# A change to a kernel

A Trainium2 kernel in Tile. Each change is traced through the code before it is run; then its result is given, and at the end why.

## The inputs

From the reference program:

~~~python
D_MODEL = 2048
BATCH = 1
SEQ = 256
DEPTH = 1
HEAD_DIM = 128
ROPE_DIM = HEAD_DIM // 4
ROPE_THETA = 500000.0
BLK = 128
RMS_EPS = 1e-6
DIL_GROUPS = ((128, 1), (512, 4), (2048, 16))
N_DIL_GROUPS = len(DIL_GROUPS)
DIL_HEADS = 4
DIL_WIDTH = N_DIL_GROUPS * DIL_HEADS * HEAD_DIM
DIL_OUT = DIL_HEADS * HEAD_DIM
DIFF_HEADS = 4
DIFF_QK = DIFF_HEADS * 2 * HEAD_DIM
DIFF_OUT = DIFF_HEADS * 2 * HEAD_DIM
IN_SPLITS = (DIL_WIDTH, DIL_WIDTH, DIL_WIDTH, DIFF_QK, DIFF_QK, DIFF_OUT, D_MODEL, D_MODEL)
D_IN = sum(IN_SPLITS)
D_FF = 5632
kernel_name = 'hybrid_dilated_diff_macaron_layer'
_drawn_inputs = setup_inputs
def setup_inputs(seed: int = 0) -> dict:
    key = jax.random.key(seed)
    ks = jax.random.split(key, 32)
    f32 = jnp.float32
    def dense(k, fan_in, fan_out):
        return jax.random.normal(k, (DEPTH, fan_in, fan_out), f32) * fan_in ** -0.5
    def gain(k, n):
        return 1.0 + 0.02 * jax.random.normal(k, (DEPTH, n), f32)
    def small(k, n):
        return 0.1 * jax.random.normal(k, (DEPTH, n), f32)
    x = jax.random.normal(ks[0], (BATCH, SEQ, D_MODEL), f32)
    positions = (jnp.arange(SEQ, dtype=jnp.int32)[None, :]
                 + jax.random.randint(ks[1], (BATCH, 1), 0, 1024, dtype=jnp.int32))
    return {
        'x': x,
        'positions': positions,
        'ffn1_norm': gain(ks[2], D_MODEL),
        'ffn1_w_gate': dense(ks[3], D_MODEL, D_FF),
        'ffn1_w_up': dense(ks[4], D_MODEL, D_FF),
        'ffn1_w_down': dense(ks[5], D_FF, D_MODEL),
        'mix_norm': gain(ks[6], D_MODEL),
        'w_in': dense(ks[7], D_MODEL, D_IN),
        'dil_q_norm': gain(ks[8], HEAD_DIM),
        'dil_k_norm': gain(ks[9], HEAD_DIM),
        'diff_q_norm': gain(ks[10], HEAD_DIM),
        'diff_k_norm': gain(ks[11], HEAD_DIM),
        'diff_lq1': small(ks[12], HEAD_DIM),
        'diff_lk1': small(ks[13], HEAD_DIM),
        'diff_lq2': small(ks[14], HEAD_DIM),
        'diff_lk2': small(ks[15], HEAD_DIM),
        'diff_subln': gain(ks[16], 2 * HEAD_DIM),
        'w_dil_branch': dense(ks[17], DIL_OUT, D_MODEL),
        'w_diff_branch': dense(ks[18], DIFF_OUT, D_MODEL),
        'w_out': dense(ks[19], D_MODEL, D_MODEL),
        'ffn2_norm': gain(ks[20], D_MODEL),
        'ffn2_w_gate': dense(ks[21], D_MODEL, D_FF),
        'ffn2_w_up': dense(ks[22], D_MODEL, D_FF),
        'ffn2_w_down': dense(ks[23], D_FF, D_MODEL),
    }
def setup_inputs(seed=0):
    import zlib
    import numpy as np
    out = dict(_drawn_inputs(seed))
    spreads = {}
    factors = {'ffn1_norm': 5.712,
     'mix_norm': 4.023,
     'dil_q_norm': 30.072,
     'dil_k_norm': 29.239,
     'diff_q_norm': 6.834,
     'diff_k_norm': 7.088,
     'diff_subln': 49.703,
     'ffn2_norm': 25.91}
    for name, (base, spread) in spreads.items():
        noise = np.random.default_rng([zlib.crc32(name.encode()), seed]).standard_normal(out[name].shape)
        drawn = base * np.exp(spread * noise) if base else spread * noise
        out[name] = jnp.asarray(drawn.astype(out[name].dtype))
    for name, factor in factors.items():
        out[name] = (out[name] * factor).astype(out[name].dtype)
    return out
~~~

## The kernel

This version passes the check below.

~~~python
import heapq
import itertools
import math
from contextlib import ExitStack
import concourse.bass as bass
import concourse.tile as tile
from concourse import mybir
from concourse.masks import make_identity
from concourse._compat import with_exitstack
F32 = mybir.dt.float32
F32R = mybir.dt.float32r
I32 = mybir.dt.int32
AF = mybir.ActivationFunctionType
ALU = mybir.AluOpType
AX = mybir.AxisListType
PSUM = bass.MemoryType.PSUM
P = 128
NT = 2
S = P * NT
D = 2048
KD = D // P
FF = 5632
KF = FF // P
CH = 512
LEAD = 56
BLOCK_WAIT = 8
GRP = 2
RAW_BUFS = 4
SPL_BUFS = 5
FFN_SPL = 0
FFN_RAW = 2
WINO = (3, 5)
WINO_DOWN = (3, 6)
HALVES = (6, 5)
DIL_G, DIL_H = 3, 4
DIFF_H = 4
ROPE = 32
EPS = 1e-6
SCALE = P ** -0.5
NEG = -1.0e30
LAM_INIT = 0.8 - 0.6 * math.exp(0.0)
INV_FREQ = [float.fromhex(s) for s in (
    '0x1.0p+0', '0x1.c2ef76p-2', '0x1.8d275ep-3', '0x1.5dc95ap-4', '0x1.341190p-5', '0x1.0f5386p-6',
    '0x1.ddee9cp-8', '0x1.a4ee40p-9', '0x1.72ba44p-10', '0x1.46831ap-11', '0x1.1f91f0p-12',
    '0x1.fa8b84p-14', '0x1.be2188p-15', '0x1.88ec22p-16', '0x1.5a0f4ep-17', '0x1.30c94ep-18')]
TWO_PI = (6.25, 17.0 / 512.0, -19.0 * 2.0 ** -20)
TWO_PI_REST = 2.0 * math.pi - sum(TWO_PI)
MAGIC = 12582912.0
@with_exitstack
def hybrid_layer_kernel(ctx: ExitStack, tc: tile.TileContext, a: dict, out: bass.AP):
    nc = tc.nc
    const = ctx.enter_context(tc.tile_pool(name="const", bufs=1))
    small = ctx.enter_context(tc.tile_pool(name="small", bufs=4))
    wraw = ctx.enter_context(tc.tile_pool(name="wraw", bufs=RAW_BUFS))
    wspl = ctx.enter_context(tc.tile_pool(name="wspl", bufs=SPL_BUFS))
    work = ctx.enter_context(tc.tile_pool(name="work", bufs=1))
    dram = ctx.enter_context(tc.tile_pool(name="dram", bufs=2, space=bass.MemoryType.DRAM))
    ps_mm = ctx.enter_context(tc.tile_pool(name="ps_mm", bufs=4, space=PSUM))
    ps_tr = ctx.enter_context(tc.tile_pool(name="ps_tr", bufs=2, space=PSUM))
    ps_s = ctx.enter_context(tc.tile_pool(name="ps_s", bufs=1, space=PSUM))
    groups = 0
    last_hi = last_lo = None
    later = []
    serial = itertools.count()
    def defer(wait, fn):
        heapq.heappush(later, (groups + wait, next(serial), fn))
    def tick():
        nonlocal groups
        groups += 1
        while later and later[0][0] <= groups:
            heapq.heappop(later)[2]()
    def flush():
        while later:
            heapq.heappop(later)[2]()
    more_spl = []
    more_raw = []
    spl_turn, raw_turn = itertools.count(), itertools.count()
    def raw_tile():
        pool = wraw
        if more_raw and next(raw_turn) % (RAW_BUFS + FFN_RAW) >= RAW_BUFS:
            pool = more_raw[0]
        return pool.tile([P, GRP, CH], F32, name="raw")
    def split_tiles():
        pool = wspl
        if more_spl and next(spl_turn) % (SPL_BUFS + FFN_SPL) >= SPL_BUFS:
            pool = more_spl[0]
        return pool.tile([P, GRP, CH], F32R, name="w_hi"), pool.tile([P, GRP, CH], F32R, name="w_lo")
    def parts(src, n=GRP):
        nonlocal last_hi, last_lo
        hi, lo = split_tiles()
        last_hi = nc.scalar.activation(hi[:, :n], src, AF.Copy)
        last_lo = nc.vector.tensor_tensor(lo[:, :n], src, hi[:, :n].bitcast(F32), op=ALU.subtract)
        return hi, lo
    def weight_groups(w, n0, nk):
        nonlocal last_hi, last_lo
        for k0 in range(0, nk, GRP):
            raw = raw_tile()
            hi, lo = split_tiles()
            step = 1 if groups == 0 else GRP
            for g in range(0, GRP, step):
                ks = slice(g, g + step)
                nc.sync.dma_start(raw[:, ks], w[(k0 + g) * P:(k0 + g + step) * P, n0:n0 + CH]
                                  .rearrange("(k p) n -> p k n", p=P))
                last_hi = nc.scalar.activation(hi[:, ks], raw[:, ks], AF.Copy)
                last_lo = nc.vector.tensor_tensor(lo[:, ks], raw[:, ks], hi[:, ks].bitcast(F32), op=ALU.subtract)
            yield k0, hi, lo
    def linear(w, n0, xh, xl, nk, ahead=None):
        ps = [ps_mm.tile([P, CH], F32, name="mm") for _ in range(NT)]
        for k0, hi, lo in weight_groups(w, n0, nk):
            if ahead is not None and k0:
                ahead(k0 // GRP)
            for kk in range(GRP):
                k = k0 + kk
                if ahead is not None and k == 1:
                    ahead(0)
                for t in range(NT):
                    sl = slice(t * P, (t + 1) * P)
                    nc.tensor.matmul(ps[t], xh[:, k, sl], hi[:, kk], start=k == 0, stop=False)
                    nc.tensor.matmul(ps[t], xh[:, k, sl], lo[:, kk], start=False, stop=False)
                    nc.tensor.matmul(ps[t], xl[:, k, sl], hi[:, kk], start=False, stop=k == nk - 1)
            tick()
        return ps
    def three(ps, xs, ws, start, stop):
        (h, l), (wh, wl) = xs, ws
        nc.tensor.matmul(ps, h, wh, start=start, stop=False)
        nc.tensor.matmul(ps, h, wl, start=False, stop=False)
        nc.tensor.matmul(ps, l, wh, start=False, stop=stop)
    def sums_of_x(pool, pairs, xh, xl, name):
        sx = {}
        for u in pairs:
            f = raw_tile()
            x, sm = f[:, 0].rearrange("p (k s) -> p k s", s=S), f[:, 1].rearrange("p (i m) -> p i m", m=P)
            nc.vector.tensor_tensor(x, xh[:, 2 * u:2 * u + 2].bitcast(F32), xl[:, 2 * u:2 * u + 2].bitcast(F32),
                                    op=ALU.add)
            a00, a01, a10, a11 = x[:, 0, :P], x[:, 1, :P], x[:, 0, P:], x[:, 1, P:]
            nc.vector.tensor_tensor(sm[:, 0], a10, a11, op=ALU.add)
            nc.vector.tensor_tensor(sm[:, 1], sm[:, 0], a00, op=ALU.subtract)
            nc.vector.tensor_tensor(sm[:, 2], a10, a00, op=ALU.subtract)
            nc.vector.tensor_tensor(sm[:, 3], a01, sm[:, 1], op=ALU.subtract)
            h, l = pool.tile([P, 4, P], F32R, name=f"{name}_h{u}"), pool.tile([P, 4, P], F32R, name=f"{name}_l{u}")
            nc.scalar.activation(h, sm, AF.Copy)
            nc.vector.tensor_tensor(l, sm, h.bitcast(F32), op=ALU.subtract)
            sx[u] = h, l
        return sx
    roles = itertools.count()
    def two_chunks(cols, xh, xl, nk, sx, tmp):
        four = [ps_mm.tile([P, CH], F32, name="mm") for _ in range(4)]
        def other():
            tr = [ps_tr.tile([P, 2, S], F32, name="tr").rearrange("p a b -> p (a b)") for _ in range(2)]
            sc = ps_s.tile([P, 2, CH], F32, name="s")
            return [*tr, sc[:, 0], sc[:, 1]]
        (c00, c01, c10, c11), (p1, p5, p6, p7) = (four, other()) if next(roles) % 2 else (other(), four)
        c = ((c00, c01), (c10, c11))
        e, u2, x, y = (tmp.tile([P, CH], F32, name=n) for n in ("e", "u2", "x", "y"))
        nu, first_sum, last_sum = nk // 2, min(sx), max(sx)
        for u in range(nu):
            raw = []
            for w, n0 in cols:
                r = raw_tile()
                nc.sync.dma_start(r, w[2 * u * P:(2 * u + 2) * P, n0:n0 + CH].rearrange("(k p) n -> p k n", p=P))
                raw.append(r)
            op = lambda k, t: (xh[:, 2 * u + k, t * P:(t + 1) * P], xl[:, 2 * u + k, t * P:(t + 1) * P])
            if u not in sx:
                for i in range(2):
                    hi, lo = parts(raw[i])
                    for k in range(2):
                        for t in range(NT):
                            three(c[t][i], op(k, t), (hi[:, k], lo[:, k]), u == 0 and k == 0, u == nu - 1 and k == 1)
                    tick()
                continue
            st, sp = u == first_sum, u == last_sum
            sm = lambda i: (sx[u][0][:, i], sx[u][1][:, i])
            part = lambda hl, k: (hl[0][:, k], hl[1][:, k])
            (b00, b10), (b01, b11) = ([r[:, k] for k in range(2)] for r in raw)
            b = parts(raw[0])
            three(p1, op(0, 0), part(b, 0), st, sp)
            three(c00, op(1, 0), part(b, 1), False, False)
            b = parts(raw[1][:, 1:], 1)
            three(c01, sm(3), part(b, 0), False, False)
            nc.vector.tensor_tensor(b00, b01, b00, op=ALU.subtract)
            nc.vector.tensor_tensor(b01, b01, b11, op=ALU.subtract)
            nc.vector.tensor_tensor(b11, b11, b00, op=ALU.subtract)
            nc.vector.tensor_tensor(b10, b10, b11, op=ALU.subtract)
            tick()
            b = parts(raw[0])
            three(p5, sm(0), part(b, 0), st, sp)
            three(c10, op(1, 1), part(b, 1), False, False)
            b = parts(raw[1])
            three(p7, sm(2), part(b, 0), st, sp)
            three(p6, sm(1), part(b, 1), st, sp)
            tick()
            if sp:
                nc.scalar.activation(e, p1, AF.Copy)
                nc.vector.tensor_tensor(u2, p6, e, op=ALU.add)
                nc.vector.tensor_tensor(x, p5, u2, op=ALU.add)
                nc.vector.tensor_tensor(u2, p7, u2, op=ALU.add)
                nc.vector.tensor_tensor(y, p7, x, op=ALU.add)
        for acc, p in ((e, c00), (u2, c10), (x, c01), (y, c11)):
            nc.vector.tensor_tensor(acc, p, acc, op=ALU.add)
        return (e, x), (u2, y)
    last_pow = []
    def rsqrt_mean(ss, n, cols):
        v = small.tile([P, cols], F32, name=f"rv{cols}")
        nc.vector.tensor_scalar(v, ss, 1.0 / n, EPS, op0=ALU.mult, op1=ALU.add)
        r = small.tile([P, cols], F32, name=f"rr{cols}")
        last_pow.append(nc.gpsimd.tensor_tensor(r, v, mhalf[:, :cols], op=ALU.pow))
        return r
    def split(hi, lo, src, gain=None):
        if gain is None:
            nc.scalar.activation(hi, src, AF.Copy)
            nc.vector.tensor_tensor(lo, src, hi.bitcast(F32), op=ALU.subtract)
        else:
            nc.scalar.activation(hi, src, AF.Copy, scale=gain)
            nc.vector.scalar_tensor_tensor(lo, src, gain, hi.bitcast(F32), op0=ALU.mult, op1=ALU.subtract)
    def to_kmajor(srcs, xh, xl, k0, gains=None):
        for h in range(srcs[0].shape[-1] // (2 * P)):
            tr = ps_tr.tile([P, 2, S], F32, name="tr")
            for b in range(2):
                c = (2 * h + b) * P
                for t in range(NT):
                    nc.tensor.transpose(tr[:, b, t * P:(t + 1) * P], srcs[t][:, c:c + P], ident)
            k = k0 + 2 * h
            if gains is None:
                split(xh[:, k:k + 2], xl[:, k:k + 2], tr)
            else:
                for b in range(2):
                    split(xh[:, k + b], xl[:, k + b], tr[:, b], gains[:, k + b:k + b + 1])
    def turn_blocks(srcs, pool, x=None):
        r = pool.tile([P, 4, NT, 4, 32], F32, name="turned")
        for t in range(NT):
            nc.vector.transpose(r[:, :, t], srcs[t].rearrange("p (kt i q) -> p q kt i", i=32, q=4))
        d = dram.tile([4, P, NT * P], F32, name="blocks")
        nc.gpsimd.dma_start(d.rearrange("a (i q) x -> (a i) q x", q=4), r.rearrange("p q t kt j -> p q (t kt j)"))
        if x is None:
            x = pool.tile([P, 4, NT, 4, 32], F32, name="moved")
        nc.gpsimd.dma_start(x.rearrange("p a t kt j -> p a (t kt j)"), d.rearrange("a p x -> p a x"))
        return x
    def split_blocks(x, xh, xl, k0, gains=None):
        for t in range(NT):
            h, l = (y[:, k0:k0 + 4, t * P:(t + 1) * P].rearrange("p kt (a j) -> p kt a j", j=32) for y in (xh, xl))
            src = x[:, :, t].rearrange("p a kt j -> p kt a j")
            if gains is None:
                split(h, l, src)
            else:
                for kt in range(4):
                    split(h[:, kt], l[:, kt], src[:, kt], gains[:, k0 + kt:k0 + kt + 1])
    def sum_squares(ss, n, src):
        junk = work.tile([P, CH], F32, name="junk")
        nc.scalar.activation(junk, src, AF.Square, accum_out=ss[:, n:n + 1])
    def total(ss):
        tot = small.tile([P, 1], F32, name="tot")
        nc.vector.reduce_sum(tot, ss, axis=AX.X)
        return tot
    xpool = tc.tile_pool(name="xpool", bufs=1, side="right")
    xs = xpool.__enter__().tile([P, NT, D], F32, name="xs")
    x_mid = dram.tile([NT, P, D], F32, name="x_mid", bufs=1)
    xv = a["x"][0].rearrange("(t p) d -> p t d", p=P)
    ident = const.tile([P, P], F32, name="ident")
    make_identity(nc, ident)
    mhalf = const.tile([P, 8], F32, name="mhalf")
    nc.vector.memset(mhalf, -0.5)
    table = const.tile([P, 1], F32, name="table")
    nc.scalar.activation(table, mhalf[:, :1], AF.Silu)
    def gain_columns(names, name):
        n = sum(a[k].shape[1] for k in names) // P
        graw = const.tile([n, P], F32, name=name + "_raw")
        n = 0
        for k in names:
            m = a[k].shape[1] // P
            nc.scalar.dma_start(graw[n:n + m], a[k][0].rearrange("(k p) -> k p", p=P))
            n += m
        ps = ps_tr.tile([P, 2, S], F32, name="tr")
        nc.tensor.transpose(ps[:, 0, :n], graw, ident[:n, :n])
        cols = const.tile([P, n], F32, name=name)
        nc.vector.tensor_copy(cols, ps[:, 0, :n])
        return cols
    xh = const.tile([P, LEAD + KD * S], F32R, name="xh")[:, LEAD:].rearrange("p (k s) -> p k s", s=S)
    xl = const.tile([P, KD * S + P - LEAD], F32R, name="xl")[:, :KD * S].rearrange("p (k s) -> p k s", s=S)
    g1 = gain_columns(["ffn1_norm"], "g1")
    def load_x(i):
        if i < KD // 2:
            if i in (0, 1, 2, 4):
                piece = slice(i * 2 * P, max(2 * i, 1) * 2 * P)
                nc.sync.dma_start(xs[:, :, piece], xv[:, :, piece])
            cols = slice(i * 2 * P, (i + 1) * 2 * P)
            to_kmajor([xs[:, t, cols] for t in range(NT)], xh, xl, 2 * i, g1)
    load_x(0)
    def first_norm():
        ss = [small.tile([P, D // CH], F32, name="ss4") for _ in range(NT)]
        with tc.issue_after(last_hi.ins):
            for n in range(D // CH):
                for t in range(NT):
                    sum_squares(ss[t], n, xs[:, t, n * CH:(n + 1) * CH])
        return [rsqrt_mean(total(ss[t]), D, 1) for t in range(NT)]
    def ffn(wg, wu, wd, norm, done, ahead=None):
        with tc.tile_pool(name="act", bufs=1) as apool, tc.tile_pool(name="actw", bufs=1) as aw, \
                tc.tile_pool(name="actb", bufs=1) as bp, tc.tile_pool(name="acts", bufs=1) as sxp, \
                tc.tile_pool(name="actt", bufs=FFN_RAW) as wt, ExitStack() as spl:
            more_raw.append(wt)
            more_spl.append(spl)
            ah = apool.tile([P, 4 * HALVES[0], S], F32R, name="ah")
            al = apool.tile([P, 4 * HALVES[0], S], F32R, name="al")
            j = 0
            for half, count in enumerate(HALVES):
                down = wd[j * CH:(j + count) * CH]
                for i in range(count):
                    if j == 0:
                        ps = linear(wg, 0, xh, xl, KD, ahead)
                        rs = norm()
                        sg = [aw.tile([P, CH], F32, name=n) for n in ("e", "u2")]
                        for t in range(NT):
                            nc.scalar.activation(sg[t], ps[t], AF.Silu, scale=rs[t])
                        up = linear(wu, 0, xh, xl, KD)
                        sx = sums_of_x(sxp, WINO, xh, xl, "sx")
                    else:
                        out = two_chunks(((wg, j * CH), (wu, j * CH)), xh, xl, KD, sx, aw)
                        sg, up = [o[0] for o in out], [o[1] for o in out]
                        for t in range(NT):
                            nc.scalar.activation(sg[t], sg[t], AF.Silu, scale=rs[t])
                    for t in range(NT):
                        nc.vector.scalar_tensor_tensor(sg[t], up[t], rs[t], sg[t], op0=ALU.mult, op1=ALU.mult)
                    x = turn_blocks(sg, bp)
                    defer(BLOCK_WAIT, lambda x=x, i=i: split_blocks(x, ah, al, 4 * i))
                    j += 1
                sd = sums_of_x(sxp, WINO_DOWN, ah, al, "sd")
                for n in range(0, D // CH, 2):
                    if half and n == D // CH - 2:
                        break
                    y = two_chunks([(down, (n + c) * CH) for c in range(2)], ah, al, 4 * count, sd, aw)
                    for c in range(2):
                        (done if half else part)(n + c, [o[c] for o in y], bp)
                for n in range(D // CH - 2 if half else D // CH, D // CH):
                    done(n, linear(down, n * CH, ah, al, 4 * count), bp)
            more_spl.clear()
            more_raw.clear()
    def part(n, ps, _):
        cols = slice(n * CH, (n + 1) * CH)
        for t in range(NT):
            nc.vector.scalar_tensor_tensor(xs[:, t, cols], ps[t], 0.5, xs[:, t, cols], op0=ALU.mult, op1=ALU.add)
    def residual(n, ps, scale, gains, ss, pool, keep=None):
        cols = slice(n * CH, (n + 1) * CH)
        for t in range(NT):
            nc.vector.scalar_tensor_tensor(xs[:, t, cols], ps[t], scale, xs[:, t, cols],
                                           op0=ALU.mult, op1=ALU.add)
        src = [xs[:, t, cols] for t in range(NT)]
        if keep is not None:
            nc.sync.dma_start(keep.rearrange("t p d -> p t d")[:, :, cols], xs[:, :, cols])
        def turn():
            x = turn_blocks(src, pool)
            defer(BLOCK_WAIT, lambda: split_blocks(x, xh, xl, 4 * n, gains))
        def squares():
            for t in range(NT):
                sum_squares(ss[t], n, src[t])
        if n < D // CH - 1:
            defer(1, turn)
        else:
            defer(2, lambda: to_kmajor(src, xh, xl, 4 * n, gains))
        defer(3, squares)
    H = ROPE // 2
    mask = const.tile([P, DIL_G, S], F32, name="mask")
    dmask = const.tile([P, S], F32, name="dmask")
    cosb = const.tile([P, NT, ROPE], F32, name="cosb")
    sinb = const.tile([P, NT, ROPE], F32, name="sinb")
    qkg = const.tile([P, 4, P], F32, name="qkg")
    neg_lam = const.tile([P, 1], F32, name="neg_lam")
    def masks():
        both = work.tile([P, 2, P], I32, name="junk")
        di, dm = both[:, 0], both[:, 1]
        nc.gpsimd.iota(di, pattern=[[-1, P]], base=0, channel_multiplier=1)
        nc.vector.tensor_scalar(mask[:, 0, P:], di, 0.0, None, op0=ALU.is_lt)
        nc.vector.tensor_scalar(mask[:, 0, :P], di, 0.0, None, op0=ALU.is_gt)
        for g, r in ((1, 4), (2, 16)):
            nc.vector.tensor_scalar(dm, di, r - 1, None, op0=ALU.bitwise_and)
            nc.vector.tensor_scalar(mask[:, g, :P], dm, 0.0, None, op0=ALU.not_equal)
            nc.vector.tensor_tensor(mask[:, g, P:], mask[:, g, :P], mask[:, 0, P:], op=ALU.max)
        nc.vector.tensor_scalar(mask, mask, NEG, None, op0=ALU.mult)
        nc.vector.memset(dmask[:, :P], 0.0)
        nc.vector.tensor_copy(dmask[:, P:], mask[:, 0, P:])
    def rotary():
        posf = const.tile([P, NT], F32, name="posf")
        nc.vector.tensor_copy(posf, pos)
        freq = const.tile([P, H], F32, name="freq")
        for i, f in enumerate(INV_FREQ):
            nc.vector.memset(freq[:, i:i + 1], f)
        ang = const.tile([P, NT, H], F32, name="ang")
        turns = const.tile([P, NT, H], F32, name="turns")
        for t in range(NT):
            nc.vector.tensor_scalar(ang[:, t], freq, posf[:, t:t + 1], None, op0=ALU.mult)
        nc.vector.tensor_scalar(turns, ang, 1.0 / (2.0 * math.pi), MAGIC, op0=ALU.mult, op1=ALU.add)
        nc.vector.tensor_scalar(turns, turns, -MAGIC, None, op0=ALU.add)
        for part in (*TWO_PI, TWO_PI_REST):
            nc.vector.scalar_tensor_tensor(ang, turns, -part, ang, op0=ALU.mult, op1=ALU.add)
        aabs = turns
        nc.vector.scalar_tensor_tensor(aabs, ang, -1.0, ang, op0=ALU.mult, op1=ALU.max)
        hpi = const.tile([P, 1], F32, name="hpi")
        nc.vector.memset(hpi, math.pi / 2.0)
        sh = const.tile([P, NT, H], F32, name="sh")
        chf = const.tile([P, NT, H], F32, name="chf")
        nc.scalar.activation(sh, ang, AF.Sin, scale=0.5)
        nc.scalar.activation(chf, aabs, AF.Sin, scale=-0.5, bias=hpi)
        nc.vector.scalar_tensor_tensor(sinb[:, :, H:], sh, 2.0, chf, op0=ALU.mult, op1=ALU.mult)
        nc.vector.tensor_scalar(sinb[:, :, :H], sinb[:, :, H:], -1.0, None, op0=ALU.mult)
        nc.vector.tensor_tensor(sh, sh, sh, op=ALU.mult)
        for i in range(2):
            nc.vector.tensor_scalar(cosb[:, :, i * H:(i + 1) * H], sh, -2.0, 1.0, op0=ALU.mult, op1=ALU.add)
    pos = const.tile([P, NT], I32, name="pos")
    lam_in = []
    def table_loads():
        with tc.issue_after(last_pow[-1].ins):
            small_loads()
    def small_loads():
        for i, n in enumerate(("dil_q_norm", "dil_k_norm", "diff_q_norm", "diff_k_norm")):
            nc.gpsimd.dma_start(qkg[:, i], a[n].to_broadcast([P, P]))
        lq = work.tile([P, 4, P], F32, name="junk")
        for i, n in enumerate(("diff_lq1", "diff_lk1", "diff_lq2", "diff_lk2")):
            nc.gpsimd.dma_start(lq[:, i], a[n].to_broadcast([P, P]))
        lam_in.append(lq)
        with nc.allow_non_contiguous_dma(reason="256 positions"):
            nc.gpsimd.dma_start(pos, a["positions"].rearrange("b (t p) -> p (b t)", p=P))
    def head_gains():
        lq = lam_in[0]
        le = const.tile([P, 2], F32, name="le")
        for i in range(2):
            nc.vector.tensor_tensor(lq[:, 2 * i], lq[:, 2 * i], lq[:, 2 * i + 1], op=ALU.mult)
            nc.vector.reduce_sum(le[:, i:i + 1], lq[:, 2 * i], axis=AX.X)
        nc.scalar.activation(le, le, AF.Exp)
        nc.vector.tensor_tensor(neg_lam, le[:, 1:2], le[:, 0:1], op=ALU.subtract)
        nc.vector.tensor_scalar(neg_lam, neg_lam, -LAM_INIT, None, op0=ALU.add)
    later_gains = []
    def other_gains():
        cols = gain_columns(["mix_norm", "ffn2_norm", "diff_subln"], "g2")
        gsub = const.tile([P, 2], F32, name="gsub")
        nc.vector.tensor_scalar(gsub, cols[:, 2 * KD:], 1.0 - LAM_INIT, None, op0=ALU.mult)
        later_gains.extend((cols[:, :KD], cols[:, KD:2 * KD], gsub))
    defer(20, other_gains)
    def pinned(fn):
        with tc.issue_after(last_hi.ins), tc.issue_after(last_lo.ins):
            fn()
    defer(34, table_loads)
    defer(28, lambda: pinned(masks))
    defer(40, lambda: pinned(rotary))
    defer(48, lambda: pinned(head_gains))
    ss = [small.tile([P, D // CH], F32, name="ss4") for _ in range(NT)]
    ffn(a["ffn1_w_gate"][0], a["ffn1_w_up"][0], a["ffn1_w_down"][0], first_norm,
        lambda n, ps, pool: residual(n, ps, 0.5, later_gains[0], ss, pool, x_mid), lambda g: load_x(g + 1))
    rstd = []
    mix_ss = ss
    w_in = a["w_in"][0]
    o_dq, o_dk, o_dv = 0, 1536, 3072
    o_fq, o_fk, o_fv = 4608, 5632, 6656
    o_ga, o_gb = 7680, 9728
    first = linear(w_in, o_fq, xh, xl, KD)
    xpool.__exit__(None, None, None)
    mix = ExitStack()
    midc = mix.enter_context(tc.tile_pool(name="midc", bufs=1))
    midw_pool = tc.tile_pool(name="midw", bufs=1)
    midw = midw_pool.__enter__()
    oa_h = midc.tile([P, DIL_H, S], F32R, name="oa_h")
    oa_l = midc.tile([P, DIL_H, S], F32R, name="oa_l")
    ob_h = midc.tile([P, 2 * DIFF_H, S], F32R, name="ob_h")
    ob_l = midc.tile([P, 2 * DIFF_H, S], F32R, name="ob_l")
    def qk_chunk(c0, gain, dst, is_key, ps=None):
        ps = ps or linear(w_in, c0, xh, xl, KD)
        if not rstd:
            rstd.extend(rsqrt_mean(total(mix_ss[t]), D, 1) for t in range(NT))
        q = midw.tile([P, NT, 4, P], F32, name="q")
        sq = work.tile([P, CH], F32, name="junk")
        for t in range(NT):
            qt = q[:, t].rearrange("p h d -> p (h d)")
            nc.scalar.activation(qt, ps[t], AF.Copy, scale=rstd[t])
            s4 = small.tile([P, 4], F32, name="s4")
            sq = work.tile([P, CH], F32, name="junk")
            nc.scalar.activation(sq, qt, AF.Square)
            nc.vector.reduce_sum(s4, sq.rearrange("p (h d) -> p h d", d=P), axis=AX.X)
            r4 = rsqrt_mean(s4, P, 4)
            for h in range(4):
                nc.vector.scalar_tensor_tensor(q[:, t, h], q[:, t, h], r4[:, h:h + 1], qkg[:, gain],
                                               op0=ALU.mult, op1=ALU.mult)
            ra = midw.tile([P, 4, ROPE], F32, name="ra", bufs=2)
            rb = midw.tile([P, 4, ROPE], F32, name="rb", bufs=2)
            cb = cosb[:, t, None, :].to_broadcast([P, 4, ROPE])
            nc.vector.tensor_tensor(ra, q[:, t, :, :ROPE], cb, op=ALU.mult)
            for i in range(2):
                sb = sinb[:, t, None, i * H:(i + 1) * H].to_broadcast([P, 4, H])
                nc.vector.tensor_tensor(rb[:, :, i * H:(i + 1) * H], q[:, t, :, (1 - i) * H:(2 - i) * H], sb,
                                        op=ALU.mult)
            nc.vector.tensor_tensor(q[:, t, :, :ROPE], ra, rb, op=ALU.add)
        src = [q[:, t].rearrange("p h d -> p (h d)") for t in range(NT)]
        if is_key:
            turn_blocks(src, midw, dst)
        else:
            x = q.rearrange("p t h (a j) -> p (t h a j)", j=32).rearrange("p (a t h j) -> p a t h j", a=4, t=NT, h=4)
            turn_blocks(src, midw, x)
            def arrange():
                for t in range(NT):
                    nc.scalar.activation(dst[:, :, t * P:(t + 1) * P].rearrange("p h (a j) -> p h a j", j=32),
                                         x[:, :, t].rearrange("p a h j -> p h a j"), AF.Copy)
            defer(BLOCK_WAIT - 2, arrange)
    def all_keys(k, c, h, nt):
        return k[:, c, :, :nt, h].rearrange("p a t j -> p t a j")
    def keys_out(ps):
        return ps.rearrange("p (t a j) -> p t a j", a=4, j=32)
    def v_chunk(c0, dst, n0):
        ps = linear(w_in, c0, xh, xl, KD)
        for t in range(NT):
            nc.scalar.activation(dst[:, t, n0:n0 + CH], ps[t], AF.Copy, scale=rstd[t])
    def keys(t):
        return (t + 1) * P
    fpool = tc.tile_pool(name="fpool", bufs=1, side="right")
    fp = fpool.__enter__()
    fq = fp.tile([P, 2 * DIFF_H, S], F32, name="fq")
    fk = fp.tile([P, 2, 4, NT, 4, 32], F32, name="fk")
    fv = fp.tile([P, NT, 2 * P * DIFF_H], F32, name="fv")
    for i in range(2):
        qk_chunk(o_fq + i * CH, 2, fq[:, 4 * i:4 * i + 4], False, None if i else first)
        qk_chunk(o_fk + i * CH, 3, fk[:, i], True)
        v_chunk(o_fv + i * CH, fv, i * CH)
    def diff_head(h):
        prs = []
        def scores(t):
            n = keys(t)
            ps = ps_s.tile([P, 2, CH], F32, name="s")
            pr = midw.tile([P, 2, S], F32, name="pr", bufs=2)
            den = small.tile([P, 2], F32, name="den")
            nm = small.tile([P, 2], F32, name="nm")
            for c in range(2):
                i, hh = divmod(2 * h + c, 4)
                nc.tensor.matmul(keys_out(ps[:, c, :n]), fq[:, 2 * h + c, t * P:(t + 1) * P],
                                 all_keys(fk, i, hh, t + 1),
                                 start=True, stop=True)
            for c in range(2):
                nc.vector.scalar_tensor_tensor(pr[:, c, :n], ps[:, c, :n], SCALE, dmask[:, S - n:],
                                               op0=ALU.mult, op1=ALU.add)
            nc.vector.tensor_reduce(nm, pr[:, :, :n], axis=AX.X, op=ALU.max, negate=True)
            for c in range(2):
                nc.scalar.activation(pr[:, c, :n], pr[:, c, :n], AF.Exp, bias=nm[:, c:c + 1],
                                     accum_out=den[:, c:c + 1])
            rd = small.tile([P, 2], F32, name="rd")
            nc.vector.reciprocal(rd, den)
            nc.vector.tensor_tensor(rd[:, 1:2], rd[:, 1:2], neg_lam, op=ALU.mult)
            nc.vector.tensor_scalar(pr[:, 0, :n], pr[:, 0, :n], rd[:, 0:1], None, op0=ALU.mult)
            nc.vector.scalar_tensor_tensor(pr[:, 0, :n], pr[:, 1, :n], rd[:, 1:2], pr[:, 0, :n],
                                           op0=ALU.mult, op1=ALU.add)
            prs.append(pr)
        def turn():
            aT = ps_tr.tile([P, 2, S], F32, name="tr")
            for t in range(NT):
                for kt in range(t + 1):
                    nc.tensor.transpose(aT[:, kt, t * P:(t + 1) * P], prs[t][:, 0, kt * P:(kt + 1) * P], ident)
            at = midw.tile([P, 2, S], F32, name="at", bufs=2)
            nc.scalar.activation(at[:, 0], aT[:, 0], AF.Copy)
            nc.scalar.activation(at[:, 1, P:], aT[:, 1, P:], AF.Copy)
            prs.append(at)
        def values():
            at = prs[2]
            on = midw.tile([P, NT, 2 * P], F32, name="on", bufs=1)
            for t in range(NT):
                po = ps_s.tile([P, 2, CH], F32, name="s")
                for kt in range(t + 1):
                    nc.tensor.matmul(po[:, 0, :2 * P], at[:, kt, t * P:(t + 1) * P],
                                     fv[:, kt, h * 2 * P:(h + 1) * 2 * P], start=kt == 0, stop=kt == t)
                so = small.tile([P, 1], F32, name="so")
                nc.scalar.activation(on[:, t], po[:, 0, :2 * P], AF.Square, accum_out=so)
                ro = rsqrt_mean(so, 2 * P, 1)
                nc.scalar.activation(on[:, t], po[:, 0, :2 * P], AF.Copy, scale=ro)
            prs.append(on)
        def turn_out():
            on = prs[3]
            tr = ps_tr.tile([P, 2, S], F32, name="tr")
            for b in range(2):
                for t in range(NT):
                    nc.tensor.transpose(tr[:, b, t * P:(t + 1) * P], on[:, t, b * P:(b + 1) * P], ident)
            for b in range(2):
                split(ob_h[:, 2 * h + b], ob_l[:, 2 * h + b], tr[:, b], later_gains[2][:, b:b + 1])
        return (0, lambda: scores(0)), (2, lambda: scores(1)), (5, turn), (7, values), (10, turn_out)
    for h in range(DIFF_H):
        for wait, stage in diff_head(h):
            defer(8 + 14 * h + wait, stage)
    dpool = tc.tile_pool(name="dpool", bufs=1)
    dp = dpool.__enter__()
    dq = dp.tile([P, DIL_G * DIL_H, S], F32, name="dq")
    dk = dp.tile([P, DIL_G, 4, NT, DIL_H, 32], F32, name="dk")
    dv = dp.tile([P, NT, DIL_G * DIL_H * P], F32, name="dv")
    for g in range(DIL_G):
        qk_chunk(o_dq + g * CH, 0, dq[:, 4 * g:4 * g + 4], False)
        qk_chunk(o_dk + g * CH, 1, dk[:, g], True)
        v_chunk(o_dv + g * CH, dv, g * CH)
    flush()
    fpool.__exit__(None, None, None)
    def dil_head(h):
        prs = []
        pts = []
        po = []
        def scores(t):
            n = keys(t)
            ps = ps_s.tile([P, 2, CH], F32, name="s")
            pf = ps.rearrange("p a b -> p (a b)")[:, :DIL_G * n].rearrange("p (g n) -> p g n", n=n)
            for g in range(DIL_G):
                nc.tensor.matmul(keys_out(pf[:, g]), dq[:, 4 * g + h, t * P:(t + 1) * P], all_keys(dk, g, h, t + 1),
                                 start=True, stop=True, skip_group_check=True)
            pr = midw.tile([P, DIL_G, S], F32, name="pr", bufs=2)
            pv = pr.rearrange("p g n -> p (g n)")[:, :DIL_G * n].rearrange("p (g n) -> p g n", n=n)
            nc.vector.scalar_tensor_tensor(pv, pf, SCALE, mask[:, :, S - n:], op0=ALU.mult, op1=ALU.add)
            nm = small.tile([P, 1], F32, name="nm1")
            nc.vector.tensor_reduce(nm, pv, axis=AX.XY, op=ALU.max, negate=True)
            den = small.tile([P, 1], F32, name="den1")
            nc.scalar.activation(pv, pv, AF.Exp, bias=nm, accum_out=den)
            rd = small.tile([P, 1], F32, name="rd1")
            nc.vector.reciprocal(rd, den)
            nc.vector.tensor_scalar(pv, pv, rd, None, op0=ALU.mult)
            prs.append(pv)
        def turn(g):
            tr = ps_tr.tile([P, 2, S], F32, name="tr")
            for t in range(NT):
                for kt in range(t + 1):
                    nc.tensor.transpose(tr[:, kt, t * P:(t + 1) * P], prs[t][:, g, kt * P:(kt + 1) * P], ident)
            pt = midw.tile([P, 2, S], F32, name="at", bufs=2)
            nc.scalar.activation(pt[:, 0], tr[:, 0], AF.Copy)
            nc.scalar.activation(pt[:, 1, P:], tr[:, 1, P:], AF.Copy)
            pts.append(pt)
        def values(g):
            if g == 0:
                po.append(ps_tr.tile([P, 2, S], F32, name="tr"))
            o, pt = po[0], pts[g]
            col = (4 * g + h) * P
            nc.tensor.matmul(o[:, 0, :S], dv[:, 0, col:col + P], pt[:, 0], start=g == 0, stop=False)
            nc.tensor.matmul(o[:, 0, P:S], dv[:, 1, col:col + P], pt[:, 1, P:], start=False,
                             stop=g == DIL_G - 1)
            if g == DIL_G - 1:
                split(oa_h[:, h], oa_l[:, h], o[:, 0, :S])
        return ((0, lambda: scores(0)), (1, lambda: scores(1)), (3, lambda: turn(0)),
                (4, lambda: (values(0), turn(1))), (5, lambda: (values(1), turn(2))), (6, lambda: values(2)))
    for h in range(DIL_H):
        for wait, stage in dil_head(h):
            defer(2 + 5 * h + wait, stage)
    gpool = tc.tile_pool(name="gpool", bufs=1, side="right")
    gp = gpool.__enter__()
    sig = gp.tile([P, NT, D], F32, name="sig")
    for n in range(D // CH):
        ps = linear(w_in, o_ga + n * CH, xh, xl, KD)
        for t in range(NT):
            nc.scalar.activation(sig[:, t, n * CH:(n + 1) * CH], ps[t], AF.Sigmoid, scale=rstd[t])
    flush()
    dpool.__exit__(None, None, None)
    midw_pool.__exit__(None, None, None)
    ypool = tc.tile_pool(name="ypool", bufs=1)
    yp = ypool.__enter__()
    yh = yp.tile([P, KD, S], F32R, name="yh")
    yl = yp.tile([P, KD, S], F32R, name="yl")
    ywpool = tc.tile_pool(name="yw", bufs=2)
    yw = ywpool.__enter__()
    ybpool = tc.tile_pool(name="yb", bufs=1)
    yb = ybpool.__enter__()
    for n in range(D // CH):
        ps = linear(w_in, o_gb + n * CH, xh, xl, KD)
        sgb = []
        for t in range(NT):
            z = yw.tile([P, CH], F32, name="z")
            nc.scalar.activation(z, ps[t], AF.Sigmoid, scale=rstd[t])
            sgb.append(z)
        pa = linear(a["w_dil_branch"][0], n * CH, oa_h, oa_l, DIL_H)
        ys = [yw.tile([P, CH], F32, name="y") for _ in range(NT)]
        def dil_part(n=n, pa=pa, ys=ys):
            for t in range(NT):
                nc.vector.tensor_tensor(ys[t], pa[t], sig[:, t, n * CH:(n + 1) * CH], op=ALU.mult)
        defer(2, dil_part)
        pb = linear(a["w_diff_branch"][0], n * CH, ob_h, ob_l, 2 * DIFF_H)
        def diff_part(pb=pb, ys=ys, sgb=sgb):
            for t in range(NT):
                nc.vector.tensor_tensor(sgb[t], pb[t], sgb[t], op=ALU.mult)
                nc.vector.tensor_tensor(ys[t], ys[t], sgb[t], op=ALU.add)
        defer(1, diff_part)
        def turn_y(n=n, ys=ys):
            if n < D // CH - 1:
                x = turn_blocks(ys, yb)
                defer(BLOCK_WAIT - 2, lambda: split_blocks(x, yh, yl, 4 * n))
            else:
                defer(1, lambda: to_kmajor(ys, yh, yl, 4 * n))
        defer(2, turn_y)
    gpool.__exit__(None, None, None)
    xpool = ctx.enter_context(tc.tile_pool(name="xpool2", bufs=1, side="right"))
    xs = xpool.tile([P, NT, D], F32, name="xs")
    nc.sync.dma_start(xs, x_mid.rearrange("t p d -> p t d"))
    ss = [small.tile([P, D // CH], F32, name="ss4") for _ in range(NT)]
    for n in range(D // CH):
        ps = linear(a["w_out"][0], n * CH, yh, yl, KD)
        residual(n, ps, 1.0, later_gains[1], ss, yb)
    ybpool.__exit__(None, None, None)
    ywpool.__exit__(None, None, None)
    ypool.__exit__(None, None, None)
    mix.close()
    ov = out[0].rearrange("(t p) d -> t p d", p=P)
    def finish(n, ps, _):
        cols = slice(n * CH, (n + 1) * CH)
        for t in range(NT):
            nc.vector.scalar_tensor_tensor(xs[:, t, cols], ps[t], 0.5, xs[:, t, cols], op0=ALU.mult, op1=ALU.add)
            nc.sync.dma_start(ov[t][:, cols], xs[:, t, cols])
    ffn(a["ffn2_w_gate"][0], a["ffn2_w_up"][0], a["ffn2_w_down"][0],
        lambda: [rsqrt_mean(total(ss[t]), D, 1) for t in range(NT)], finish)
_INS = ['x', 'positions', 'ffn1_norm', 'ffn1_w_gate', 'ffn1_w_up', 'ffn1_w_down', 'mix_norm', 'w_in',
        'dil_q_norm', 'dil_k_norm', 'diff_q_norm', 'diff_k_norm', 'diff_lq1', 'diff_lk1', 'diff_lq2',
        'diff_lk2', 'diff_subln', 'w_dil_branch', 'w_diff_branch', 'w_out', 'ffn2_norm', 'ffn2_w_gate',
        'ffn2_w_up', 'ffn2_w_down']
def kernel(**inputs):
    import numpy as _np
    import concourse.bacc as _bacc
    import concourse.tile as _tile
    from concourse import mybir as _mybir
    from concourse.bass_utils import run_bass_kernel_spmd as _run
    nc = _bacc.Bacc("TRN2", target_bir_lowering=False, num_devices=1)
    arrays, aps = {}, {}
    for name in _INS:
        arr = _np.ascontiguousarray(inputs[name])
        arrays[f"in_{name}_dram"] = arr
        aps[name] = nc.dram_tensor(f"in_{name}_dram", arr.shape, _mybir.dt.from_np(arr.dtype),
                                   kind="ExternalInput").ap()
    out = nc.dram_tensor("out_0_dram", (1, S, D), F32, kind="ExternalOutput").ap()
    with _tile.TileContext(nc, schedule_with_timeline_sim=True) as tc:
        hybrid_layer_kernel(tc, aps, out)
    r = _run(nc, [arrays], core_ids=[0])
    return r.results[0]["out_0_dram"]
~~~

## The check

Each version is built for the chip and then run in the instruction-level simulator with its race detector on. The run must end, and the outputs must be finite and agree with the reference within bounds. A version can fail by a data race, a semaphore race, a deadlock, NaN or inf, wrong values, a read of memory that it has not written, or a refusal by the build. The simulator fills memory that was never written with NaN and refuses most reads of bytes that still belong to an earlier tile. Tile gives a tile its slot at its first write; tiles of one tag take their slots in the order in which the code first writes them, while other ready work may be reordered; a deadlock over slots is found when the kernel is built. The race detector takes semaphore waits and drains, with what follows from them, as order. Queue order serves between TensorE's matmuls and transposes, except in the row-tile case below; on another engine it does not order a compute instruction's write after an earlier compute instruction's read, whatever the distance. It also counts as data races, when nothing orders them, two engines on one PSUM bank and 32-partition quadrant, reads included; two matmuls from different row tiles of one tiling mode into one bank and quadrant; and two Pool instructions in which different Q7 cores both read or both write the same 16 partitions, the cores being counted from each operand's start partition. A wait on an engine's compute instruction covers its earlier compute instructions. Most reads of SBUF or PSUM bytes last written under another tensor's name are refused, padding included.

## Change 1, to the kernel above

~~~diff
--- before.py
+++ after.py
@@ -31,6 +31,7 @@
 FFN_RAW = 2
 WINO = (3, 5)
 WINO_DOWN = (3, 6)
+WINO_OUT = (1, 3)
 HALVES = (6, 5)
 DIL_G, DIL_H = 3, 4
 DIFF_H = 4
@@ -127,7 +128,7 @@
         nc.tensor.matmul(ps, l, wh, start=False, stop=stop)
     def sums_of_x(pool, pairs, xh, xl, name):
         sx = {}
-        for u in pairs:
+        for i, u in enumerate(pairs):
             f = raw_tile()
             x, sm = f[:, 0].rearrange("p (k s) -> p k s", s=S), f[:, 1].rearrange("p (i m) -> p i m", m=P)
             nc.vector.tensor_tensor(x, xh[:, 2 * u:2 * u + 2].bitcast(F32), xl[:, 2 * u:2 * u + 2].bitcast(F32),
@@ -137,7 +138,7 @@
             nc.vector.tensor_tensor(sm[:, 1], sm[:, 0], a00, op=ALU.subtract)
             nc.vector.tensor_tensor(sm[:, 2], a10, a00, op=ALU.subtract)
             nc.vector.tensor_tensor(sm[:, 3], a01, sm[:, 1], op=ALU.subtract)
-            h, l = pool.tile([P, 4, P], F32R, name=f"{name}_h{u}"), pool.tile([P, 4, P], F32R, name=f"{name}_l{u}")
+            h, l = pool.tile([P, 4, P], F32R, name=f"{name}_h{i}"), pool.tile([P, 4, P], F32R, name=f"{name}_l{i}")
             nc.scalar.activation(h, sm, AF.Copy)
             nc.vector.tensor_tensor(l, sm, h.bitcast(F32), op=ALU.subtract)
             sx[u] = h, l
@@ -225,15 +226,16 @@
             else:
                 for b in range(2):
                     split(xh[:, k + b], xl[:, k + b], tr[:, b], gains[:, k + b:k + b + 1])
-    def turn_blocks(srcs, pool, x=None):
+    def turn_blocks(srcs, pool, x=None, queue=None):
+        queue = queue or nc.sync
         r = pool.tile([P, 4, NT, 4, 32], F32, name="turned")
         for t in range(NT):
             nc.vector.transpose(r[:, :, t], srcs[t].rearrange("p (kt i q) -> p q kt i", i=32, q=4))
         d = dram.tile([4, P, NT * P], F32, name="blocks")
-        nc.gpsimd.dma_start(d.rearrange("a (i q) x -> (a i) q x", q=4), r.rearrange("p q t kt j -> p q (t kt j)"))
+        queue.dma_start(d.rearrange("a (i q) x -> (a i) q x", q=4), r.rearrange("p q t kt j -> p q (t kt j)"))
         if x is None:
             x = pool.tile([P, 4, NT, 4, 32], F32, name="moved")
-        nc.gpsimd.dma_start(x.rearrange("p a t kt j -> p a (t kt j)"), d.rearrange("a p x -> p a x"))
+        queue.dma_start(x.rearrange("p a t kt j -> p a (t kt j)"), d.rearrange("a p x -> p a x"))
         return x
     def split_blocks(x, xh, xl, k0, gains=None):
         for t in range(NT):
@@ -319,7 +321,7 @@
                             nc.scalar.activation(sg[t], sg[t], AF.Silu, scale=rs[t])
                     for t in range(NT):
                         nc.vector.scalar_tensor_tensor(sg[t], up[t], rs[t], sg[t], op0=ALU.mult, op1=ALU.mult)
-                    x = turn_blocks(sg, bp)
+                    x = turn_blocks(sg, bp, queue=nc.gpsimd)
                     defer(BLOCK_WAIT, lambda x=x, i=i: split_blocks(x, ah, al, 4 * i))
                     j += 1
                 sd = sums_of_x(sxp, WINO_DOWN, ah, al, "sd")
@@ -651,13 +653,15 @@
     yw = ywpool.__enter__()
     ybpool = tc.tile_pool(name="yb", bufs=1)
     yb = ybpool.__enter__()
+    ysum_pool = tc.tile_pool(name="ysum", bufs=1)
+    ysum = ysum_pool.__enter__()
+    sx = sums_of_x(ysum, WINO, xh, xl, "sx")
     for n in range(D // CH):
-        ps = linear(w_in, o_gb + n * CH, xh, xl, KD)
-        sgb = []
-        for t in range(NT):
-            z = yw.tile([P, CH], F32, name="z")
-            nc.scalar.activation(z, ps[t], AF.Sigmoid, scale=rstd[t])
-            sgb.append(z)
+        if n % 2 == 0:
+            zs = two_chunks([(w_in, o_gb + (n + c) * CH) for c in range(2)], xh, xl, KD, sx, ysum)
+        sgb = [z[n % 2] for z in zs]
+        for t in range(NT):
+            nc.scalar.activation(sgb[t], sgb[t], AF.Sigmoid, scale=rstd[t])
         pa = linear(a["w_dil_branch"][0], n * CH, oa_h, oa_l, DIL_H)
         ys = [yw.tile([P, CH], F32, name="y") for _ in range(NT)]
         def dil_part(n=n, pa=pa, ys=ys):
@@ -682,9 +686,13 @@
     xs = xpool.tile([P, NT, D], F32, name="xs")
     nc.sync.dma_start(xs, x_mid.rearrange("t p d -> p t d"))
     ss = [small.tile([P, D // CH], F32, name="ss4") for _ in range(NT)]
+    sy = sums_of_x(ysum, WINO_OUT, yh, yl, "sx")
     for n in range(D // CH):
-        ps = linear(a["w_out"][0], n * CH, yh, yl, KD)
+        if n == 0:
+            zs = two_chunks([(a["w_out"][0], c * CH) for c in range(2)], yh, yl, KD, sy, ysum)
+        ps = [z[n] for z in zs] if n < 2 else linear(a["w_out"][0], n * CH, yh, yl, KD)
         residual(n, ps, 1.0, later_gains[1], ss, yb)
+    ysum_pool.__exit__(None, None, None)
     ybpool.__exit__(None, None, None)
     ywpool.__exit__(None, None, None)
     ypool.__exit__(None, None, None)
~~~

### Trace

1. The hunks in order.
 - `WINO_OUT = (1, 3)`: new pair list.
 - `sums_of_x`: tags become `{name}_h{i}` and `{name}_l{i}`, numbered by position rather than by pair.
 - `turn_blocks`: both DMAs go on `queue`, by default `nc.sync`. The calls in `qk_chunk`, `residual` and `turn_y` move to SP.
 - `ffn`: its own call keeps `nc.gpsimd`.
 - Gate-b loop: pool `ysum` opens (tags sx_*, e, u2, x, y). `two_chunks` runs at n = 0 and 2, sigmoid runs in place, and tag `z` goes.
 - w_out: `sy` is built from yh/yl, columns 0 and 1 come from one `two_chunks`, and `ysum` closes first.

2. Tags. In `ffn`, sx and sd keep different names, so h0 of each is a separate slot. sd is rewritten per half under its own tag, after its last readers. In `ysum`, `sy` reuses sx_h0..sx_l1. The last reader of the old ones is `two_chunks` at n = 2, traced earlier, and `sy` is looked up by u = 1, 3 in its own dictionary. The loop variable `i` does not collide with another variable.

3. Space. `ysum` is 4 × 2048 for e, u2, x, y plus 4 × 2048 for sx, 16384 bytes.
 - y phase: midc 24576, yh/yl 32768, yw 4096 (y only), yb 8192, ysum 16384, right side sig or xs 16384; 102400.
 - ffn phase, on the same base pools: xs 16384, act 49152, actw 8192, actb 8192, acts 16384, actt 8192; 106496.

 The new peak is 4096 bytes below one that already fits, with sums unchanged in the ffn. Pool exits stay last in, first out.

4. PSUM roles. ffn1 calls `two_chunks` 5 + 2 + 5 + 1 = 13 times, so indices 0 to 12 are used. Gate-b n = 0 takes 13 (odd: c in mm, p in tr/s), n = 2 takes 14 (c in tr/s, p in mm), and w_out takes 15 (c in mm). ffn2 starts at 16, even, which is ffn1's own parity from index 0.

5. Does index 14, holding both tr slots from u = 0 to the end, block deferred work that needs tr? At n = 2 the queue holds `diff_part(1)` (tick 1), `split_blocks(0)` and `turn_y(1)` (tick 2), then `split_blocks(1)` (tick 8). None takes a tr tile, since `turn_blocks` transposes on VectorE into SBUF. Not a problem.

6. The same question for w_out. `turn_y(3)` runs at tick 2 and defers `to_kmajor` to tick 3, which takes two tr tiles one after the other. Index 15 puts c in mm and p1, p5 in tr. At u = 1, p1 is written before tick 3 and takes one slot. Both `to_kmajor` tiles pass through the other in turn, then p5 takes it. p1 frees at u = 3, and its completion does not need k = 12..15. No cycle forms.

7. mm slots at w_out and at n = 2. Before tick 1 only u = 0, i = 0 runs, writing two of the four banks. At n = 2 these are tr/s. At w_out they are mm slots of `pa`, already read by `dil_part` in pb's second tick. Tick 1 emits `diff_part`, freeing pb, before c01 and c11 are first written. Enough slots exist.

8. Is yh written before its reads? `sy` needs k = 2, 3 and 6, 7. `split_blocks(0)` is traced at n = 2 tick 2 and `split_blocks(1)` at tick 8, both before `sy`. k = 8..11 comes from `split_blocks(2)` at w_out tick 2, needed at u = 4. k = 12..15 comes at tick 3, needed at u = 6. All producers precede their readers.

9. e, u2, x, y lifetimes. zs[t] is (e, x) for t = 0 and (u2, y) for t = 1, so n even takes e, u2 and n odd takes x, y. `diff_part(1)` still reads old x, y at tick 1 of n = 2, and the new ones are first written at u = 5. At w_out `diff_part(3)` is tick 1 and the first write is at u = 3. `residual` reads zs at once. The sigmoid keeps `scale=rstd[t]`.

10. yb with one buffer. At n = 2 tick 2, `split_blocks(0)` and `turn_y(1)` have the same group key (g0+6). The split has the lower serial, so it runs first. `ys`, with two buffers for two tiles, is read by `turn_y(0)` at pa's tick 2 before `dil_part(1)` in pb.

11. SP queue. After the w_out pair, `residual(0)` and `residual(1)` come back to back, so both `turn`s run at tick T+1 while both splits run at T+9. The second "moved" DMA waits for the slot that `split_blocks(0)` frees, and it now shares SP with the weight loads traced for T+2 to T+9. ffn1's second half has the same pair. Can SP block the weights, and so the splits? Only if each engine follows trace order strictly. The check lets other ready work be reordered. `other_gains` shows it happening: it runs at tick 20, inside index 0 (ticks 17 to 32), where c00 and c01 hold both tr slots. Its TensorE transpose waits for a slot freed only after later TensorE matmuls, and that code passes. Here `split_blocks(0)` needs only its own moved data and gains, and weight loads need only raw slots. Both are ready without the blocked DMA, so the slot frees.

12. SP legality. The copies are fp32 to fp32, with neither cast nor accumulate. The Trainium skill's DMA page ties only cast and accumulate to GpSimd. It also says same-queue DMAs are not ordered, so the `d` write and read need a semaphore; they share tile `d`, a dependency that Tile tracks. The q view is written only after its transposes, through tracked accesses.

13. Values. With pairs (1, 3), c starts at u = 0 and stops at u = 7. The p banks start at u = 1, stop at u = 3 and are read there, and u = 2 runs plainly. This is the scheme the ffn uses with other indices, with split fp32 parts.

14. Pool end. No deferred function touches `ysum` after its exit. `split_blocks` for n = 2 still comes after yb's exit at the same distance as before.

15. Forecast: every place closes. The riskiest new access is the second "moved" DMA on SP, closed by `split_blocks(0)` being independent of it and schedulable ahead. The w_out tr slots close by index 15 being odd. A pass is expected, with slot deadlock the residual risk.

Verdict before the run: it passes the check (chance of passing: 84 in 100).

### Result

The version passed the check. It also gave the right result on a Trainium2 chip.

## Why change 1 passed

A near version read memory that it had not written, or went out of bounds:

~~~text
RuntimeError: Attempt to read data for sbuf tensor yh_9732 (id: 1779) accessed memory that's potentially conflicting with
  - al_138 (line 303, id: 24)
  - pr_9395 (line 602, id: 1723)
~~~

From that version to this one:

~~~diff
--- before.py
+++ after.py
@@ -32,4 +32,5 @@
 WINO = (3, 5)
 WINO_DOWN = (3, 6)
+WINO_OUT = (1, 3)
 HALVES = (6, 5)
 DIL_G, DIL_H = 3, 4
@@ -128,5 +129,5 @@
     def sums_of_x(pool, pairs, xh, xl, name):
         sx = {}
-        for u in pairs:
+        for i, u in enumerate(pairs):
             f = raw_tile()
             x, sm = f[:, 0].rearrange("p (k s) -> p k s", s=S), f[:, 1].rearrange("p (i m) -> p i m", m=P)
@@ -138,5 +139,5 @@
             nc.vector.tensor_tensor(sm[:, 2], a10, a00, op=ALU.subtract)
             nc.vector.tensor_tensor(sm[:, 3], a01, sm[:, 1], op=ALU.subtract)
-            h, l = pool.tile([P, 4, P], F32R, name=f"{name}_h{u}"), pool.tile([P, 4, P], F32R, name=f"{name}_l{u}")
+            h, l = pool.tile([P, 4, P], F32R, name=f"{name}_h{i}"), pool.tile([P, 4, P], F32R, name=f"{name}_l{i}")
             nc.scalar.activation(h, sm, AF.Copy)
             nc.vector.tensor_tensor(l, sm, h.bitcast(F32), op=ALU.subtract)
@@ -686,5 +687,5 @@
     nc.sync.dma_start(xs, x_mid.rearrange("t p d -> p t d"))
     ss = [small.tile([P, D // CH], F32, name="ss4") for _ in range(NT)]
-    sy = sums_of_x(ysum, WINO, yh, yl, "sx")
+    sy = sums_of_x(ysum, WINO_OUT, yh, yl, "sx")
     for n in range(D // CH):
         if n == 0:
~~~

The most fragile place is `sy = sums_of_x(ysum, WINO_OUT, yh, yl, "sx")`, traced before the w_out ticks that write the end of `yh`. It reads k = 2u and 2u + 1. `WINO_OUT = (1, 3)` gives k = 2, 3 and 6, 7. `split_blocks(0)` is traced at tick 2 of the n = 2 `two_chunks` and `split_blocks(1)` at tick 8, so both writers come first.

For n = 2, `turn_y` runs at pa(3)'s second tick. `defer(BLOCK_WAIT - 2, ...)` adds 6: 4 are pb(3)'s ticks, so k = 8..11 is written at w_out tick 2. k = 12..15 follows at tick 3 through `to_kmajor`.

The near version passed `WINO`, whose pair 5 reads k = 10, 11, with no writer traced yet. Its message names a read of `yh_9732` over bytes of `al_138` and `pr_9395`. It names no columns, but of the pairs read only pair 5 is unwritten. The check states the rule that this message enforces: most reads of bytes last written under another tensor's name are refused. Tile cannot order a read behind a write traced later.

The plain terms reach k = 8 at u = 4 and k = 12 at u = 6, after both writers. In `ffn`, `WINO` is safe: `load_x` or `residual` has filled all 16 k before `sx` is built.

The trace in hindsight. Step 8 decided it: it lists which k `sy` needs and the tick that writes each, and it places k = 8..11 at w_out tick 2. That is the fact the near version broke. Recounted: 102400 and 106496 bytes in step 3, role indices 13, 14 and 15 in step 4, and ticks 17 to 32 in step 11.

Step 11 leaned on Tile reordering ready work and on `other_gains` as its example. The pass settles that the second "moved" DMA on SP causes no slot deadlock in this build. The chip run gave the right values.

To carry over. When a whole-tensor precomputation is placed ahead of a loop whose deferred callbacks still fill that tensor, list each index it reads and the tick at which that index's writer is traced. A pair list that is safe for one operand may reach unwritten columns of another.
